# A change to a kernel

A Trainium2 kernel in raw Bass. Each change is traced through the code before it is run; then its result is given, and at the end why.

## The inputs

From the reference program:

~~~python
D_MODEL = 1024
BATCH = 1
SEQ = 128
DEPTH = 2
DEC_BATCH = 1
DEC_SEQ = 256
PAST_LEN = 128
F32 = jnp.float32
NEG = -1e30
GRID_W = 64
HEAD_DIM = 64
SCALE = HEAD_DIM ** -0.5
ROPE_BASE = 10000.0
EPS = 1e-6
HG_HEADS = 4
HG_DK = 64
HG_DV = 64
HG_W = HG_HEADS * HG_DK
HG_CHUNK = 16
WIN_HEADS = 6
WIN_KV = 2
WIN = 128
POOL_GROUPS = 4
POOL_GC = 64
POOL_W = POOL_GROUPS * POOL_GC
POOL_SIZES = (2, 4, 8, 16)
NA_HEADS = 4
NA_KH = 8
NA_KW = 16
NA_QW = 16
NA_SPAN = NA_QW + NA_KW
QBLK = 128
N_BRANCH = 4
BRANCH_W = (HG_W, WIN_HEADS * HEAD_DIM, POOL_W, NA_HEADS * HEAD_DIM)
MIX_W = sum(BRANCH_W)
IN_SIZES = (HG_W, HG_W, HG_W, HG_W, HG_W,
            WIN_HEADS * HEAD_DIM, WIN_KV * HEAD_DIM, WIN_KV * HEAD_DIM,
            POOL_W,
            NA_HEADS * HEAD_DIM, NA_HEADS * HEAD_DIM, NA_HEADS * HEAD_DIM)
IN_COLS = sum(IN_SIZES)
N_EXPERTS = 32
TOP_K = 4
D_EXPERT = 256
D_SHARED = 256
ROUTED_SCALE = 2.5
MOE_BLK = 128
~~~

The reference program's inputs, by name, type and shape:

~~~text
x_prompt: float32 [1, 128, 1024]
x_sample: float32 [1, 256, 1024]
cache_win_k: float32 [1, 2, 128, 2, 64]
cache_win_v: float32 [1, 2, 128, 2, 64]
cache_na_k: float32 [1, 2, 128, 4, 64]
cache_na_v: float32 [1, 2, 128, 4, 64]
state_hgrn: float32 [1, 2, 2, 4, 64, 64]
c: float32 [1, 1024]
c_ctx: float32 [1024]
w_mod: float32 [2, 1024, 6144]
b_mod: float32 [2, 6144]
norm1_g: float32 [2, 1024]
norm2_g: float32 [2, 1024]
w_in: float32 [2, 1024, 2944]
w_mgate: float32 [2, 1024, 4096]
b_mgate: float32 [2, 4096]
hg_lb: float32 [2, 2, 256]
hg_onorm: float32 [2, 64]
win_qn: float32 [2, 64]
win_kn: float32 [2, 64]
win_sink: float32 [2, 6]
pool_w: float32 [2, 4, 64, 64]
pool_scale: float32 [2, 256]
na_qn: float32 [2, 64]
na_kn: float32 [2, 64]
na_rpb: float32 [2, 4, 15, 31]
w_branch: float32 [2, 1152, 1024]
w_out: float32 [2, 1024, 1024]
w_router: float32 [2, 1024, 32]
b_router: float32 [2, 32]
w_eg: float32 [2, 32, 1024, 256]
w_eu: float32 [2, 32, 1024, 256]
w_ed: float32 [2, 32, 256, 1024]
w_sg: float32 [2, 1024, 256]
w_su: float32 [2, 1024, 256]
w_sd: float32 [2, 256, 1024]
~~~

## The kernel

This version passes the check below. Parts that the changes do not touch are left out, as marked.

~~~python
import concourse.bass as bass
from concourse import mybir
from contextlib import ExitStack
F32 = mybir.dt.float32
ALU = mybir.AluOpType
ACT = mybir.ActivationFunctionType
AX = mybir.AxisListType
P = 128
D = 1024
KC = D // P
T = 384
NT = T // P
DEPTH = 2
HD = 64
SCALE = HD ** -0.5
EPS = 1e-6
NEG = -1e30
CH = 16
TC = P // CH
NCH = T // CH
NH = 10
NE = 32
DE = 256
TOPK = 4
ROUTED_SCALE = 2.5
SLOT = KC * 512
NSLOT = 4
NJ = 48
FAR = 1 << 20
U32 = mybir.dt.uint32
I32 = mybir.dt.int32
NBANK = 4
PADU = 416
UPOS = (8, 152, 280)
NATW = 1664
SROW = 26
SM = {}
# ... lines 38 to 42 left out
SMW = _at
CN = {}
# ... lines 45 to 51 left out
CNW = _at
class Cursor:
    def __init__(self, order):
        self.order, self.at = order, 0
    def next(self):
        i = self.order[self.at]
        self.at = (self.at + 1) % len(self.order)
        return i
    def restart(self):
        self.at = 0
SLOT_ORDER = (2, 3, 0, 1) * 4 + 2 * (2, 3, 0, 1, 3, 0) + (2, 3, 0, 1) + (2, 3)
JOB_SLOTS = ((0, 1), (2, 3))
def head_place(i):
    if i < 6:
        g = i // 3
        return i % 3, 3, 0, 64 * g, 768 + 64 * g, 64 * g, 2 + i // 2, 64 * (i % 2)
    h = i - 6
    return 4 + h // 2, 6 + h // 2, 1 + h // 2, 64 * (h % 2), 1408 + 64 * h, 128 + 64 * h, 7 + h // 2, 64 * (h % 2)
BRANCH_CHUNKS = ((0, 1), (2, 3, 4), (5, 6), (7, 8))
PASSES = ((0, 2), (1, 3))
UNITS = 2 * KC
PROJ = [[(1, 0, 128), (1, 128, 128), (1, 256, 128), (1, 384, 128)],
# ... lines 74 to 78 left out
GROUPS = [(b, tr, c0, n, t) for b, groups in enumerate(PROJ) for tr, c0, n in groups
          for t in ((None,) if tr else range(NT))]
EARLY = sum(g[0] < 2 for g in GROUPS)
LATE = (len(GROUPS) - EARLY) // 2
def nat_col(c):
    if c < 1024:
        return c - 768
    return c - 1280 + 256 if c < 1920 else c - 2176 + 896
def build(nc, A, O):
    ctx = ExitStack()
    with ctx:
        def sb(name, shape):
            return ctx.enter_context(nc.sbuf_tensor(name, shape, F32))
        def sem(name):
            return ctx.enter_context(nc.semaphore(name))
# ... lines 94 to 100 left out
        mod_rows = sb("mod_rows", [P, 512])
        uT = sb("uT", [P, 2, PADU])
        yT = sb("yT", [P, 9, T])
        con = sb("con", [P, CNW])
# ... lines 105 to 111 left out
        scT = sb("scT", [P, KC, 2])
        mT = sb("mT", [P, 6, KC, 2])
# ... lines 114 to 121 left out
        def moe(*shape):
            n = shape[0] * (shape[1] if len(shape) > 1 else 1)
            x = sig[0][:, :, :].rearrange("p a b -> p (a b)")[:, lease[0]:lease[0] + n]
            lease[0] += n
            assert lease[0] <= 2 * T
            return x if len(shape) == 1 else x.rearrange("p (a b) -> p a b", b=shape[1])
# ... lines 128 to 132 left out
        def ib(name, shape, dt):
            return ctx.enter_context(nc.sbuf_tensor(name, shape, dt))
# ... lines 135 to 147 left out
        table_d = nc.dram_tensor("job_table", [P * NJ, 2], F32, kind="Internal").ap()
        h2_d = nc.dram_tensor("h2_rows", [T, D], F32, kind="Internal").ap()
        sum_d = nc.dram_tensor("expert_sums", [T, D], F32, kind="Internal").ap()
        arena = sb("arena", [P, 11520])
        used = [0]
        def new_phase():
            used[0] = 0
        def ar(*shape):
            n = 1
            for s in shape:
                n *= s
            a = arena[:, used[0]:used[0] + n]
            used[0] += n
            assert used[0] <= 11520, used[0]
            if len(shape) == 2:
                return a.rearrange("p (a b) -> p a b", b=shape[1])
            if len(shape) == 3:
                return a.rearrange("p (a b c) -> p a b c", b=shape[1], c=shape[2])
            return a
        QE, KE, QX, L, C, DD = (ar(2, T) for _ in range(6))
        S = ar(2, SROW, HD)
        kdN = ar(NT, 256)
        VX = ar(4, TC * HD)
# ... lines 171 to 193 left out
        XG = [ar(D), ar(D)]
        XT = [ar(KC, P), ar(KC, P)]
        Y = [ar(D), ar(D)]
# ... lines 197 to 199 left out
        vb = [ctx.enter_context(nc.psum_tensor(f"vb{i}", [P, 512], F32)) for i in range(NBANK)]
        ab = [ctx.enter_context(nc.psum_tensor(f"ab{i}", [P, 512], F32)) for i in range(NBANK)]
        def c_(name):
            return con[:, CN[name][0]:CN[name][1]]
        def s_(name):
            return sm[:, SM[name][0]:SM[name][1]]
        ident = c_("ident")
# ... lines 207 to 210 left out
        loaded = [sem(f"slot_loaded{i}") for i in range(NSLOT)]
        freed = [sem(f"slot_freed{i}") for i in range(NSLOT)]
        start_in = sem("start_in")
        params_in = sem("params_in")
        mod_rows_ready = sem("mod_rows_ready")
        h_scaled = sem("h_scaled")
        params_fetched = sem("params_fetch_started")
        silu_c_ready = sem("silu_c_ready")
        c_loaded = sem("c_loaded")
        x_ready = sem("x_ready")
        sq_ready = sem("sq_ready")
        h_ready = sem("h_ready")
        root_wanted = sem("root_wanted")
# ... lines 224 to 273 left out
        jobs_sp, jobs_pool, jobs_pe, jobs_act = (sem(f"job_list_ready_{e}") for e in ("sp", "pool", "pe", "act"))
# ... lines 275 to 289 left out
        def head_scales(eng, ops, k):
            c0, qn, kn, nq = ((256, "wqn", "wkn", 6), (896, "nqn", "nkn", 4))[k]
            for t in range(NT):
                X = nat[:, t, c0:c0 + 512].rearrange("p (h d) -> p h d", d=HD)
                ops.tensor_tensor(X, X, small[:, 24 * k + 8 * t:24 * k + 8 * t + 8].unsqueeze(2)
                                  .to_broadcast([P, 8, HD]), ALU.mult)
            eng.drain()
            for t in range(NT):
                X = nat[:, t, c0:c0 + 512].rearrange("p (h d) -> p h d", d=HD)
                for h0, h1, g in ((0, nq, qn), (nq, 8, kn)):
                    ops.tensor_tensor(X[:, h0:h1, :], X[:, h0:h1, :],
                                      s_(g).unsqueeze(1).to_broadcast([P, h1 - h0, HD]), ALU.mult)
        def job_pairs(eng, less=0):
            return eng.value_load(job_count[0:1, less:less + 1], min_val=T * TOPK // P // 2 - less,
                                  max_val=NJ // 2 - 2 - less)
        @block.sync
        def _(sp):
            cur = Cursor(SLOT_ORDER)
            def load(parts, s=None):
                s = cur.next() if s is None else s
                sp.wait_ge(freed[s], 1).then_inc(freed[s], -1)
                for dst, src in parts(slots[s]):
                    sp.dma_start(dst, src).then_inc(loaded[s], 32 // len(parts(slots[s])))
            with sp.Fori(0, DEPTH) as l:
                cur.restart()
                def layer(name):
                    return A[name][bass.ds(l, 1)].rearrange("l a b -> (l a) b")
                def columns(name, b, w=512):
                    load(lambda s: [(s[:, 0:KC * w].rearrange("p (c n) -> p c n", c=KC),
                                     layer(name).rearrange("(p c) n -> p c n", c=KC)[:, :, 512 * b:512 * b + w])])
                for b in range(4):
                    if b == 1:
                        sp.wait_ge(params_fetched, 1).then_inc(params_fetched, -1)
                    columns("w_mod", b)
                for b in range(6):
                    columns("w_in", b, min(512, 2944 - 512 * b))
                for b in range(4, 10):
                    columns("w_mod", b)
                for two in PASSES:
                    for nb in range(4):
                        if nb % 2 == 0:
                            def rows(s):
                                at, parts = 0, []
                                for b in two:
                                    y0, n = BRANCH_CHUNKS[b][0], len(BRANCH_CHUNKS[b])
                                    parts.append((s[:, 512 * at:512 * (at + n)].rearrange("p (c n) -> p c n", c=n),
                                                  layer("w_branch")[P * y0:P * (y0 + n), :].rearrange(
                                                      "(c p) n -> p c n", c=n)[:, :, 256 * nb:256 * nb + 512]))
                                    at += n
                                return parts
                            load(rows)
                        load(lambda s: [(s[:, 2048 * k:2048 * (k + 1)].rearrange("p (c n) -> p c n", c=KC),
                                         layer("w_mgate").rearrange("(p c) n -> p c n", c=KC)[
                                             :, :, D * b + 256 * nb:D * b + 256 * nb + 256])
                                        for k, b in enumerate(two)])
                for half in range(2):
                    load(lambda s: [(s[:, :].rearrange("p (c n) -> p c n", c=4),
                                     layer("w_out")[512 * half:512 * half + 512, :].rearrange("(c p) n -> p c n", c=4))])
                for b in range(10, 12):
                    columns("w_mod", b)
                load(lambda s: [(s[:, :].rearrange("p (c n) -> p c n", c=KC)[:, :, DE * k:DE * k + DE],
                                 layer(w).rearrange("(p c) n -> p c n", c=KC)) for k, w in enumerate(("w_sg", "w_su"))])
                load(lambda s: [(s[:, 0:2048].rearrange("p (c n) -> p c n", c=2),
                                 layer("w_sd").rearrange("(c p) n -> p c n", c=2))])
                def expert_of(j):
                    return sp.value_load(job_expert[0:1, bass.ds(j, 1)], min_val=0, max_val=NE - 1)
                def expert(name, e):
                    return A[name][bass.ds(l * NE + e, 1)].rearrange("l a b -> (l a) b")
                def ups(e, k):
                    load(lambda s: [(s[:, :].rearrange("p (c n) -> p c n", c=KC)[:, :, DE * i:DE * i + DE],
                                     expert(w, e).rearrange("(p c) n -> p c n", c=KC))
                                    for i, w in enumerate(("w_eg", "w_eu"))], JOB_SLOTS[0][k])
                def downs(e, k):
                    load(lambda s: [(s[:, 0:2048].rearrange("p (c n) -> p c n", c=2),
                                     expert("w_ed", e).rearrange("(c p) n -> p c n", c=2))], JOB_SLOTS[1][k])
                sp.wait_ge(jobs_sp, 1).then_inc(jobs_sp, -1)
                ups(expert_of(0), 0)
                ups(expert_of(1), 1)
# ... lines 368 to 373 left out
                downs(expert_of(2 * rounds + 1), 1)
            sp.wait_ge(y_ready, 1).then_inc(y_ready, -1)
            sp.dma_start(O["yT"], xT[:, :, :]).then_inc(y_stored, 16)
            sp.wait_ge(y_stored, 16)
        @block.gpsimd
        def _(pool):
            def gather(j, b):
                pool.wait_ge(xg_free, 1).then_inc(xg_free, -1)
                nc.gpsimd.tensor_copy(rows_of[b][:, :], table[:, bass.ds(j, 1), :].rearrange("p a b -> p (a b)"))
                pool.drain()
                pool.indirect_dma_start(XG[b], None, h2_d, bass.IndirectOffsetOnAxis(ap=rows_of[b][:, 0:1].bitcast(U32), axis=0),
                                        bounds_check=T - 1, oob_is_err=False).then_inc(rows_out, 16)
                pool.drain().then_inc(xg_ready, 1)
            def gather_and_add(jg, ja, b):
                nc.gpsimd.tensor_copy(sums_of[:, :], table[:, bass.ds(ja, 1), :].rearrange("p a b -> p (a b)"))
                nc.gpsimd.tensor_copy(rows_of[b][:, :], table[:, bass.ds(jg, 1), :].rearrange("p a b -> p (a b)"))
                pool.wait_ge(xg_free, 1).then_inc(xg_free, -1)
                pool.wait_ge(yj_ready, 1).then_inc(yj_ready, -1)
                pool.drain()
                pool.indirect_dma_start(XG[b], None, h2_d, bass.IndirectOffsetOnAxis(ap=rows_of[b][:, 0:1].bitcast(U32), axis=0),
                                        bounds_check=T - 1, oob_is_err=False).then_inc(rows_out, 16)
                pool.indirect_dma_start(sum_d, bass.IndirectOffsetOnAxis(ap=sums_of[:, 0:1].bitcast(U32), axis=0), Y[b], None,
                                        bounds_check=T - 1, oob_is_err=False, compute_op=ALU.add).then_inc(sums_out, 16)
                pool.drain().then_inc(xg_ready, 1)
                pool.sem_inc(yj_free, 1)
# ... lines 399 to 426 left out
        def _(pe):
            v, a, sl = Cursor(range(NBANK)), Cursor(range(NBANK)), Cursor(SLOT_ORDER)
            release = []
            def mm(out, lhsT, rhs, start, stop, last=False):
                i = nc.tensor.matmul(out, lhsT, rhs, start=start, stop=stop, skip_group_check=True)
                if release and not last:
                    i.then_inc(freed[release.pop(0)], 1)
                return i
            def group(ring, body):
                b = ring.next()
                banks, full, free = (vb, vfull, vfree) if ring is v else (ab, afull, afree)
                pe.wait_ge(free[b], 1).then_inc(free[b], -1)
                last = body(banks[b])
                last.then_inc(full[b], 1)
            def slot():
                s = sl.next()
                if s in release:
                    flush()
                pe.wait_ge(loaded[s], 32).then_inc(loaded[s], -32)
                return s, slots[s]
            def flush():
                while release:
                    pe.drain().then_inc(freed[release.pop(0)], 1)
            def run(out, pairs, chunks=False):
                for k, (x, y) in enumerate(pairs):
                    if chunks:
                        pe.wait_ge(h_ready, 1).then_inc(h_ready, -1)
                    last = mm(out, x, y, k == 0, k == len(pairs) - 1, k == len(pairs) - 1)
                return last
            def trans(bank, blocks):
                for k, x in enumerate(blocks):
                    last = nc.tensor.transpose(bank[:, P * k:P * k + P], x, ident)
                return last
            def mean_square():
                def squares(o):
                    for c in range(KC):
                        pe.wait_ge(sq_ready, 1).then_inc(sq_ready, -1)
                        last = mm(o[:, 0:T], c_("ones"), sq[:, c, :], c == 0, c == KC - 1, c == KC - 1)
                    return last
                group(a, squares)
            def wview(w, c=KC):
                return w[:, 0:c * (SLOT // c)].rearrange("p (c n) -> p c n", c=c)
            def up(b, x, w):
                pe.wait_ge(vfree[b], 1).then_inc(vfree[b], -1)
                run(vb[b][:, :], [(x(c), wview(w)[:, c, :]) for c in range(KC)]).then_inc(hid_full[b], 1)
            def hidden(b):
                pe.wait_ge(a_ready, 1).then_inc(a_ready, -1)
                group(a, lambda o: trans(o, [aa[b][:, P * f:P * f + P] for f in range(2)]))
            def down(b, w):
                pe.wait_ge(at_ready, 1).then_inc(at_ready, -1)
                wd = w[:, 0:2048].rearrange("p (c n) -> p c n", c=2)
                for n in range(2):
                    pe.wait_ge(vfree[2 + n], 1).then_inc(vfree[2 + n], -1)
                    run(vb[2 + n][:, :], [(aT[b][:, f, :], wd[:, f, 512 * n:512 * n + 512]) for f in range(2)])\
                        .then_inc(vfull[2 + n], 1)
            def turned(b):
                pe.wait_ge(xg_ready, 1).then_inc(xg_ready, -1)
                for g in range(2):
                    group(a, lambda o: trans(o, [XG[b][:, P * c:P * c + P] for c in range(4 * g, 4 * g + 4)]))
            for s in range(NSLOT):
                pe.sem_inc(freed[s], 1)
            pe.wait_ge(silu_c_ready, 1).then_inc(silu_c_ready, -1)
            with pe.Fori(0, DEPTH):
                v.restart(), a.restart(), sl.restart()
                def mod_block(b):
                    s, w = slot()
                    q = 32 * (b % 4)
                    group(a, lambda o: run(o[q:q + 2, :], [(scT[:, c, :], wview(w)[:, c, :]) for c in range(KC)]))
                    release.append(s)
                def mod_turned():
                    pe.wait_ge(mod_rows_ready, 1).then_inc(mod_rows_ready, -1)
                    group(v, lambda o: trans(o, [mod_rows[:, P * n:P * n + P] for n in range(4)]))
                block_slot = {}
                def project(i):
                    b, tr, c0, n, t = GROUPS[i]
                    if b not in block_slot:
                        block_slot[b] = slot()
                    s, w = block_slot[b]
                    width = min(512, 2944 - 512 * b)
                    wv = w[:, 0:KC * width].rearrange("p (c n) -> p c n", c=KC)
                    o0 = c0 - 512 * b
                    if tr:
                        group(a, lambda o: run(o[:, 0:T], [(wv[:, c, o0:o0 + n], hT[:, c, :]) for c in range(KC)],
                                               chunks=i == 0))
                    else:
                        group(v if c0 == 768 else a,
                              lambda o: run(o[:, 0:n], [(hT[:, c, P * t:P * t + P], wv[:, c, o0:o0 + n])
                                                        for c in range(KC)]))
                    if i + 1 == len(GROUPS) or GROUPS[i + 1][0] != b:
                        release.append(s)
                mean_square()
                for b in range(4):
                    mod_block(b)
                mod_turned()
                for i in range(EARLY):
                    project(i)
                pe.wait_ge(vproj_done, 1).then_inc(vproj_done, -1)
                for r in range(2):
                    late = EARLY + LATE * r
                    for i in range(4):
# ... lines 527 to 532 left out
                    for t in ((0, 1, 2), (0, 2, 1))[r]:
                        pe.wait_ge(vx_ready, 1).then_inc(vx_ready, -1)
                        for pr in range(2):
                            def ds(o):
                                for h2 in range(2):
                                    h = 2 * pr + h2
                                    last = mm(o[64 * h2:64 * h2 + 64, :], kdN[:, t, 64 * h:64 * h + 64], VX[:, h, :],
                                              True, True)
                                return last
# ... lines 542 to 546 left out
                            def att(o):
                                for pr in range(2):
                                    last = mm(o[:, P * pr:P * pr + P], KE[64 * h2:64 * h2 + 64, pr, P * t:P * t + P],
                                              QE[64 * h2:64 * h2 + 64, pr, P * t:P * t + P], True, True)
                                return last
                            group(v, att)
                        pe.wait_ge(att_ready, 1).then_inc(att_ready, -1)
                        def out(o):
                            for pr in range(2):
                                for h2 in range(2):
                                    q = slice(64 * h2, 64 * h2 + 64)
                                    h = 2 * pr + h2
                                    mm(o[q, P * pr:P * pr + P], nat[:, t, 64 * h:64 * h + 64], attS[:, h, :], True, False)
                                    for c in range(TC):
                                        n0 = P * t + CH * c
                                        row = TC * t + c + (t > 0) + r
                                        last = mm(o[q, P * pr + CH * c:P * pr + CH * c + CH], S[q, pr, row, :],
                                                  QX[q, pr, n0:n0 + CH], False, c == TC - 1)
                            return last
# ... lines 566 to 574 left out
                    def pmap(o):
                        for h2 in range(2):
                            q = slice(64 * h2, 64 * h2 + 64)
                            mm(o[q, 0:P], poolw[q, k, :], pl[q, k, 8:8 + P], True, True)
                            last = mm(o[q, P:T], poolw[q, k, :], pl[q, k, 152:152 + 256], True, True)
                        return last
# ... lines 581 to 590 left out
                def scores(i):
                    qc, kc, cc, p0 = head_place(i)[:4]
                    q = slice(p0, p0 + 64)
                    group(v, lambda o: mm(o[:, 0:P], qkT[q, qc, 0:P], qkT[q, kc, 0:P], True, True, True))
                    for t in (1, 2):
                        def s(o):
                            mm(o[:, 0:256], qkT[q, qc, P * t:P * t + P], qkT[q, kc, P:T], True, True)
                            return mm(o[:, 256:T], qkT[q, qc, P * t:P * t + P], kcT[q, cc, :], True, True)
                        group(v, s)
                held = {}
                def gated(two, u):
                    nb, k, n = u // 4, u // 2 % 2, u % 2
                    if u % 8 == 0:
                        held["branch"] = slot()
                    if u % 4 == 0:
                        held["gate"] = slot()
                    ys = BRANCH_CHUNKS[two[k]]
                    wm = held["gate"][1][:, 2048 * k:2048 * (k + 1)].rearrange("p (c n) -> p c n", c=KC)
                    wbv = held["branch"][1][:, :].rearrange("p (c n) -> p c n", n=512)
                    at = k * len(BRANCH_CHUNKS[two[0]])
                    col = 256 * (nb % 2) + P * n
                    group(a, lambda o: run(o[:, 0:T], [(wm[:, c, P * n:P * n + P], hT[:, c, :]) for c in range(KC)]))
                    group(v, lambda o: run(o[:, 0:T], [(wbv[:, at + j, col:col + P], yT[:, y, :])
                                                       for j, y in enumerate(ys)]))
                    if u % 4 == 3:
                        release.append(held["gate"][0])
                    if u % 8 == 7:
                        release.append(held["branch"][0])
                pe.wait_ge(yv_ready, 1).then_inc(yv_ready, -1)
                scores(0)
                for i in range(NH):
# ... lines 622 to 629 left out
                    def pv(o):
                        q = slice(op, op + 64)
                        mm(o[q, 0:P], nat[:, 0, vcol:vcol + 64], pT[i % 2][:, 0, :], True, True)
                        for t in (1, 2):
                            k0 = 1 + 3 * (t - 1)
                            last = run(o[q, P * t:P * t + P],
                                       [(nat[:, 1, vcol:vcol + 64], pT[i % 2][:, k0, :]),
                                        (nat[:, 2, vcol:vcol + 64], pT[i % 2][:, k0 + 1, :]),
                                        (vc[:, ccol:ccol + 64], pT[i % 2][:, k0 + 2, :])])
                        return last
                    group(a, pv)
                for u in range(NH, UNITS):
                    gated(PASSES[0], u)
                pe.wait_ge(ya_ready, 1).then_inc(ya_ready, -1)
                for u in range(UNITS):
                    gated(PASSES[1], u)
                flush()
                pe.wait_ge(merged_ready, 1).then_inc(merged_ready, -1)
                wo = [slot(), slot()]
                for c in range(KC):
                    group(v, lambda o: run(o[:, 0:T], [(wview(wo[k // 4][1], 4)[:, k % 4, c:D:KC], merged[:, k, :])
                                                       for k in range(KC)]))
                release.extend([wo[0][0], wo[1][0]])
# ... lines 653 to 655 left out
                def router(o):
                    for t in range(NT):
                        last = run(o[:, NE * t:NE * t + NE], [(hT[:, c, P * t:P * t + P], wr[:, c, :]) for c in range(KC)],
                                   chunks=t == 0)
                    return last
# ... lines 661 to 663 left out
                def places(o):
                    for t in range(NT):
                        run(o[:, NE * t:NE * t + NE],
                            [(c_("ones"), chosen[:, u, :]) for u in range(t)] + [(c_("before"), chosen[:, t, :])])
                    return run(o[:, NE * NT:NE * NT + NE], [(c_("ones"), chosen[:, u, :]) for u in range(NT)])
# ... lines 669 to 689 left out
                def job_slot(s):
                    pe.wait_ge(loaded[s], 32).then_inc(loaded[s], -32)
                    return s
                def job_up(b):
                    pe.wait_ge(xt_ready, 1).then_inc(xt_ready, -1)
                    s = job_slot(JOB_SLOTS[0][b])
                    up(b, lambda c: XT[b][:, c, :], slots[s])
                    release.append(s)
                def job_down(b):
                    s = job_slot(JOB_SLOTS[1][b])
                    down(b, slots[s])
                    release.append(s)
                def job_turn(b):
                    hidden(b)
                    turned(b)
# ... lines 705 to 729 left out
        def _(act):
            a = Cursor(range(NBANK))
            f = nc.scalar.activation
            def empty(body):
                b = a.next()
                act.wait_ge(afull[b], 1).then_inc(afull[b], -1)
                body(ab[b]).then_inc(afree[b], 1)
            def tell(s):
                act.drain().then_inc(s, 1)
            for b in range(NBANK):
                act.sem_inc(afree[b], 1)
            act.dma_start(cT[:, :, :], A["cT"]).then_inc(c_loaded, 16)
            act.dma_start(xT[:, :, :], A["xT"]).then_inc(start_in, 16)
            act.dma_start(con[:, :], A["con"]).then_inc(start_in, 16)
            act.wait_ge(c_loaded, 16).then_inc(c_loaded, -16)
            f(scT[:, :, :], cT[:, :, :], ACT.Silu)
            tell(silu_c_ready)
            with act.Fori(0, DEPTH) as l:
                a.restart()
                for dst, name in ((sm[:, :], "sm"), (kcT[:, :, :].rearrange("p a b -> p (a b)"), "kcT"),
                                  (vc[:, :], "vc"), (s0[:, :, :].rearrange("p a b -> p (a b)"), "s0"),
                                  (poolw[:, :, :].rearrange("p a b -> p (a b)"), "poolw")):
                    act.dma_start(dst, A[name][bass.ds(l, 1)].rearrange("l p n -> (l p) n")).then_inc(params_in, 16)
                act.dma_start(wr[:, :, :], A["w_router"][bass.ds(l, 1)].rearrange("l (p c) n -> (l p) c n", c=KC))\
                    .then_inc(params_in, 16)
                act.sem_inc(params_fetched, 1)
                def squares():
                    for c in range(KC):
                        act.wait_ge(x_ready, 1).then_inc(x_ready, -1)
                        f(sq[:, c, :], xT[:, c, :], ACT.Square).then_inc(sq_ready, 1)
                def root():
                    empty(lambda o: f(rstd[:, :], o[:, 0:T], ACT.Sqrt, bias=c_("eps"), scale=1.0 / D))
                    tell(root_ready)
                def shift(k):
                    for c in range(KC):
                        act.wait_ge(h_scaled, 1).then_inc(h_scaled, -1)
                        f(hT[:, c, 0:P], hT[:, c, 0:P], ACT.Identity, bias=mT[:, 3 * k, c, 0:1])
                        f(hT[:, c, P:T], hT[:, c, P:T], ACT.Identity, bias=mT[:, 3 * k, c, 1:2]).then_inc(h_ready, 1)
                squares()
                root()
                act.wait_ge(f_ready, 1).then_inc(f_ready, -1)
                act.dma_start(table_d.rearrange("(p j) w -> p (j w)", j=NJ), table[:, :, :].rearrange("p a b -> p (a b)"))\
                    .then_inc(table_cleared, 16)
                f(lbw[:, 1:3, :], lbw[:, 1:3, :], ACT.Exp).then_inc(logf_ready, 1)
                def mod_row(b):
                    q = 32 * (b % 4)
                    empty(lambda o: f(mod_rows[q:q + 2, :], o[q:q + 2, :], ACT.Copy))
                for b in range(4):
                    mod_row(b)
                tell(mod_rows_ready)
                shift(0)
                for dst, fn in ((qT, ACT.Copy), (sig[0], ACT.Sigmoid), (sig[1], ACT.Sigmoid)):
                    for pr in range(2):
                        empty(lambda o: f(dst[:, pr, :], o[:, 0:T], fn))
                tell(gates_in)
                def projected(i):
                    _, tr, c0, n, t = GROUPS[i]
                    if c0 in (1024, 1152):
                        empty(lambda o: f(gT[:, (c0 - 1024) // P, :], o[:, 0:T], ACT.Silu))
                    elif tr:
                        k = (c0 - 1920) // P
                        def padded(o):
                            f(uT[:, k, 8:8 + P], o[:, 0:P], ACT.Copy)
                            return f(uT[:, k, 152:152 + 256], o[:, P:T], ACT.Copy)
                        empty(padded)
                    else:
                        empty(lambda o: f(nat[:, t, nat_col(c0):nat_col(c0) + n], o[:, 0:n], ACT.Copy))
# ... lines 797 to 825 left out
                act.wait_ge(root_wanted, 1).then_inc(root_wanted, -1)
                f(small[:, 0:48], small[:, 0:48], ACT.Sqrt, bias=c_("eps"), scale=1.0 / HD).then_inc(root_ready, 1)
                act.wait_ge(bias_wanted, 1).then_inc(bias_wanted, -1)
                for h in range(4):
# ... lines 830 to 849 left out
                def exps(i):
                    act.wait_ge(exp_wanted, 1).then_inc(exp_wanted, -1)
                    s, k = sP[i % 2], 8 * (i % 2)
                    for t, (c0, n) in enumerate(((0, P), (P, T), (P + T, T))):
                        f(s[:, c0:c0 + n], s[:, c0:c0 + n], ACT.Exp, bias=sbig[:, k + t:k + t + 1],
                          accum_out=sbig[:, 16 + k + t:16 + k + t + 1])
                    f(sbig[:, 32 + k:32 + k + 3], sbig[:, k:k + 3], ACT.Exp, bias=s_("sink")[:, i:i + 1])
                    tell(exp_ready)
                def gates(two, u):
                    act.wait_ge(gb_free, 1).then_inc(gb_free, -1)
                    col = two[u // 2 % 2] * KC + 2 * (u // 4) + u % 2
                    empty(lambda o: f(gb[u % 2], o[:, 0:T], ACT.Sigmoid, bias=s_("bmg")[:, col:col + 1]))
                    tell(gb_ready)
                exps(0)
                for i in range(NH):
# ... lines 865 to 868 left out
                    if i + 1 < NH:
                        exps(i + 1)
                    gates(PASSES[0], i)
                    yc, op = head_place(i)[6:]
                    empty(lambda o: f(yT[op:op + 64, yc, :], o[op:op + 64, 0:T], ACT.Copy))
                tell(ya_ready)
                for u in range(NH, UNITS):
                    gates(PASSES[0], u)
                for u in range(UNITS):
                    gates(PASSES[1], u)
                squares()
                root()
                shift(1)
                mod_row(10)
                mod_row(11)
                tell(mod_rows_ready)
                empty(lambda o: f(sc[:, :, :], o[:, 0:NT * NE].rearrange("p (a b) -> p a b", b=NE), ACT.Sigmoid))
                tell(sc_ready)
# ... lines 887 to 892 left out
                def silus(b):
                    act.wait_ge(hid_full[b], 1).then_inc(hid_full[b], -1)
                    f(si[b], vb[b][:, 0:DE], ACT.Silu).then_inc(si_ready, 1)
                def transposed(b):
                    empty(lambda o: f(aT[b], o[:, 0:DE].rearrange("p (a b) -> p a b", b=P), ACT.Copy))
                    tell(at_ready)
                def turned(b):
                    for g in range(2):
                        empty(lambda o: f(XT[b][:, 4 * g:4 * g + 4, :], o[:, :].rearrange("p (a b) -> p a b", b=P), ACT.Copy))
                    act.drain().then_inc(xt_ready, 1)
                    tell(xg_free)
# ... lines 904 to 924 left out
        def _(dve):
            v = Cursor(range(NBANK))
            vec = nc.vector
            def settle():
                dve.drain()
            def tell(s):
                dve.drain().then_inc(s, 1)
            def empty(body):
                b = v.next()
                dve.wait_ge(vfull[b], 1).then_inc(vfull[b], -1)
                body(vb[b]).then_inc(vfree[b], 1)
            for b in range(NBANK):
                dve.sem_inc(vfree[b], 1)
            dve.sem_inc(fin_stored, 16)
            for b in range(2):
                dve.sem_inc(gb_free, 1)
            vec.memset(mod_rows[:, :], 0.0)
            vec.memset(sbr[:, :, :], NEG)
            for b in range(2):
                dve.sem_inc(xg_free, 1)
                dve.sem_inc(yj_free, 1)
            dve.wait_ge(start_in, 32).then_inc(start_in, -32)
            for t in range(NT):
                vec.tensor_copy(entry[:, t, :, 0].bitcast(U32), c_("token")[:, t:t + 1].to_broadcast([P, TOPK]))
            dve.drain().then_inc(x_ready, KC)
            with dve.Fori(0, DEPTH) as l:
                v.restart()
                vec.memset(uT[:, :, :], 0.0)
                vec.memset(table[:, :, 0].bitcast(I32), FAR)
                vec.memset(table[:, :, 1], 0.0)
                dve.wait_ge(params_in, 96).then_inc(params_in, -96)
                lbr = s_("lb").rearrange("p (a b) -> p a b", b=4)
                mx, e0, e1, su, c1, lbv = (lbw[:, k, :] for k in range(6))
                vec.tensor_tensor(mx, lbr[:, 0, :], lbr[:, 1, :], ALU.max)
# ... lines 959 to 974 left out
                settle()
                vec.tensor_copy(lbl[:, 0, :], lb[:, bass.ds(l, 1), :].rearrange("p a b -> p (a b)"))
                settle()
                vec.tensor_scalar(lbl[:, 1, :], lbl[:, 0, :], -1.0, 1.0, ALU.mult, ALU.add)
                def modulated(b0, n):
                    def add(o):
                        rows = o[:, :].rearrange("p (n x) -> p n x", x=P)
                        for b in range(b0, b0 + n):
                            q, at = 32 * (b % 4), 4 * (b % 2)
                            bias = s_("bmod")[:, 8 * b:8 * b + 8].rearrange("p (a g) -> p a g", g=2)
                            last = vec.tensor_tensor(mT[:, b // 2, at:at + 4, :], rows[:, :, q:q + 2], bias, ALU.add)
                        return last
                    empty(add)
                def scales(k):
                    settle()
                    vec.scalar_tensor_tensor(modA[:, k, :, :], mT[:, 3 * k + 1, :, :], 1.0,
                                             s_(("g1", "g2")[k]).unsqueeze(2).to_broadcast([P, KC, 2]), ALU.add, ALU.mult)
                def inverse_root():
                    dve.wait_ge(root_ready, 1).then_inc(root_ready, -1)
                    vec.reciprocal(rstd[:, :], rstd[:, :])
                    settle()
                def norm(k):
                    for c in range(KC):
                        for g, (t0, t1) in enumerate(((0, P), (P, T))):
                            last = vec.scalar_tensor_tensor(hT[:, c, t0:t1], xT[:, c, t0:t1], modA[:, k, c, g:g + 1],
                                                            rstd[:, t0:t1], ALU.mult, ALU.mult)
                        last.then_inc(h_scaled, 1)
                inverse_root()
                modulated(0, 4)
                scales(0)
                settle()
                norm(0)
                for t in range(NT):
                    empty(lambda o: vec.tensor_copy(nat[:, t, 0:256], o[:, 0:256]))
                tell(vproj_done)
                dve.wait_ge(gates_in, 1).then_inc(gates_in, -1)
# ... lines 1011 to 1020 left out
                    vec.tensor_tensor_scan(flat(C), c_("first"), flat(L), 0.0, ALU.mult, ALU.add)
# ... lines 1022 to 1128 left out
                for t in range(NT):
                    X = nat[:, t, 256:768]
                    if t > 0:
                        R = tmp[:, 0:512]
# ... lines 1133 to 1144 left out
                        X = R
# ... lines 1146 to 1175 left out
                def normalised(i):
                    dve.wait_ge(exp_ready, 1).then_inc(exp_ready, -1)
                    s, k = sP[i % 2], 8 * (i % 2)
                    vec.tensor_tensor(sbig[:, 48:51], sbig[:, 16 + k:19 + k], sbig[:, 32 + k:35 + k], ALU.add)
                    settle()
                    vec.reciprocal(sbig[:, 52:55], sbig[:, 48:51])
                    settle()
                    for t, (c0, n) in enumerate(((0, P), (P, T), (P + T, T))):
                        vec.tensor_scalar(s[:, c0:c0 + n], s[:, c0:c0 + n], sbig[:, 52 + t:53 + t], None, ALU.mult)
                    tell(p_ready)
                def gated(p, u):
                    m, g = merged[:, 2 * (u // 4) + u % 2, :], gb[u % 2]
                    dve.wait_ge(gb_ready, 1).then_inc(gb_ready, -1)
                    if p == 0 and u // 2 % 2 == 0:
                        empty(lambda o: vec.tensor_tensor(m, o[:, 0:T], g, ALU.mult))
                    else:
                        empty(lambda o: vec.tensor_tensor(g, o[:, 0:T], g, ALU.mult))
                        settle()
                        vec.tensor_tensor(m, m, g, ALU.add)
                    tell(gb_free)
# ... lines 1196 to 1200 left out
                        normalised(i + 1)
                    gated(0, i)
                dve.wait_ge(s_free, 1).then_inc(s_free, -1)
                dve.wait_ge(s_free, 1).then_inc(s_free, -1)
                for u in range(NH, UNITS):
                    gated(0, u)
                for u in range(UNITS):
                    gated(1, u)
                tell(merged_ready)
                def residual(s):
                    for c in range(KC):
                        def add(o):
                            vec.scalar_tensor_tensor(xT[:, c, 0:P], o[:, 0:P], mT[:, s, c, 0:1], xT[:, c, 0:P],
                                                     ALU.mult, ALU.add)
                            return vec.scalar_tensor_tensor(xT[:, c, P:T], o[:, P:T], mT[:, s, c, 1:2], xT[:, c, P:T],
                                                            ALU.mult, ALU.add)
                        empty(add)
                        tell(x_ready)
# ... lines 1219 to 1299 left out
                def weighted(b, g):
                    dve.wait_ge(si_ready, 1).then_inc(si_ready, -1)
                    vec.scalar_tensor_tensor(aa[b], vb[b][:, DE:2 * DE], g, si[b], ALU.mult, ALU.mult)\
                        .then_inc(vfree[b], 1)
                    tell(a_ready)
                def out_rows(dst):
                    for n in range(2):
                        dve.wait_ge(vfull[2 + n], 1).then_inc(vfull[2 + n], -1)
                        vec.tensor_copy(dst[:, 512 * n:512 * n + 512], vb[2 + n][:, :]).then_inc(vfree[2 + n], 1)
# ... lines 1309 to 1315 left out
                def job_rows(b):
                    dve.wait_ge(yj_free, 1).then_inc(yj_free, -1)
                    out_rows(Y[b])
                    tell(yj_ready)
# ... lines 1320 to 1331 left out
_OUTS = [("yT", (P, KC, T)), ("wk", (DEPTH, P, 128)), ("wv", (DEPTH, P, 128)), ("nk", (DEPTH, P, 256)),
# ... lines 1333 to 1335 left out
    con = np.zeros((P, CNW), np.float32)
    def put(name, x):
        con[:, CN[name][0]:CN[name][1]] = np.asarray(x, np.float32).reshape(P, -1)
# ... lines 1339 to 1366 left out
        for at, n in ((8, P), (152, 256)):
# ... lines 1368 to 1379 left out
def kernel(**inputs):
# ... lines 1381 to 1384 left out
    L_ = DEPTH
    def pc(x):
        return x.reshape(x.shape[:-1] + (P, KC))
    def cp(x):
        return np.swapaxes(x.reshape(x.shape[:-1] + (-1, P)), -1, -2)
    def rows(x):
        return np.broadcast_to(x[:, None, :], (L_, P, x.shape[-1]))
    x = np.concatenate([a["x_prompt"][0], a["x_sample"][0]], axis=0)
# ... lines 1393 to 1399 left out
    h["sm"] = np.concatenate([
        pc(a["norm1_g"]), pc(a["norm2_g"]),
        np.repeat(bm.reshape(L_, P, 48), 2, axis=-1),
        cp(a["b_mgate"]),
        np.tile(a["hg_onorm"], (1, 2))[:, :, None],
# ... lines 1405 to 1420 left out
    arrays, A, O = {}, {}, {}
    for k, arr in h.items():
        arr = np.ascontiguousarray(arr)
        arrays["in_" + k] = arr
        A[k] = nc.dram_tensor("in_" + k, arr.shape, mybir.dt.from_np(arr.dtype), kind="ExternalInput").ap()
    for k, shape in _OUTS:
        O[k] = nc.dram_tensor("out_" + k, shape, F32, kind="ExternalOutput").ap()
# ... lines 1428 to 1436 left out
~~~

## The check

Each version is built for the chip and then run in the instruction-level simulator with its race detector on. The run must end, and the outputs must be finite and agree with the reference within bounds. A version can fail by a data race, a semaphore race, a deadlock, NaN or inf, wrong values, a read of memory that it has not written, or a refusal by the build. The simulator fills memory that was never written with NaN and refuses most reads of bytes that still belong to an earlier tile. The race detector takes semaphore waits and drains, with what follows from them, as order. Queue order serves between TensorE's matmuls and transposes, except in the row-tile case below; on another engine it does not order a compute instruction's write after an earlier compute instruction's read, whatever the distance. It also counts as data races, when nothing orders them, two engines on one PSUM bank and 32-partition quadrant, reads included; two matmuls from different row tiles of one tiling mode into one bank and quadrant; and two Pool instructions in which different Q7 cores both read or both write the same 16 partitions, the cores being counted from each operand's start partition. A wait on an engine's compute instruction covers its earlier compute instructions. Most reads of SBUF or PSUM bytes last written under another tensor's name are refused, padding included.

## Change 1, to the kernel above

~~~diff
--- before.py
+++ after.py
@@ -59,7 +59,7 @@
         return i
     def restart(self):
         self.at = 0
-SLOT_ORDER = (2, 3, 0, 1) * 4 + 2 * (2, 3, 0, 1, 3, 0) + (2, 3, 0, 1) + (2, 3)
+SLOT_ORDER = (2, 3, 0, 1) * 3 + 2 * ((2, 3, 0, 1, 3, 0) + (2, 3, 0, 1)) + (2, 3)
 JOB_SLOTS = ((0, 1), (2, 3))
 def head_place(i):
     if i < 6:
@@ -214,6 +214,7 @@
         params_in = sem("params_in")
         mod_rows_ready = sem("mod_rows_ready")
         h_scaled = sem("h_scaled")
+        rows_cleared = sem("mod_rows_cleared")
         params_fetched = sem("params_fetch_started")
         silu_c_ready = sem("silu_c_ready")
         c_loaded = sem("c_loaded")
@@ -299,6 +300,9 @@
                 for h0, h1, g in ((0, nq, qn), (nq, 8, kn)):
                     ops.tensor_tensor(X[:, h0:h1, :], X[:, h0:h1, :],
                                       s_(g).unsqueeze(1).to_broadcast([P, h1 - h0, HD]), ALU.mult)
+        assert DEPTH == 2
+        def if_next(eng, l):
+            return eng.Fori(0, DEPTH - 1 - l)
         def job_pairs(eng, less=0):
             return eng.value_load(job_count[0:1, less:less + 1], min_val=T * TOPK // P // 2 - less,
                                   max_val=NJ // 2 - 2 - less)
@@ -310,22 +314,27 @@
                 sp.wait_ge(freed[s], 1).then_inc(freed[s], -1)
                 for dst, src in parts(slots[s]):
                     sp.dma_start(dst, src).then_inc(loaded[s], 32 // len(parts(slots[s])))
+            def columns(name, l, b, w=512):
+                load(lambda s: [(s[:, 0:KC * w].rearrange("p (c n) -> p c n", c=KC),
+                                 A[name][bass.ds(l, 1)].rearrange("l (p c) n -> (l p) c n", c=KC)[
+                                     :, :, 512 * b:512 * b + w])])
+            for b in range(4):
+                columns("w_mod", 0, b)
             with sp.Fori(0, DEPTH) as l:
                 cur.restart()
                 def layer(name):
                     return A[name][bass.ds(l, 1)].rearrange("l a b -> (l a) b")
-                def columns(name, b, w=512):
-                    load(lambda s: [(s[:, 0:KC * w].rearrange("p (c n) -> p c n", c=KC),
-                                     layer(name).rearrange("(p c) n -> p c n", c=KC)[:, :, 512 * b:512 * b + w])])
-                for b in range(4):
+                for b in range(6):
                     if b == 1:
                         sp.wait_ge(params_fetched, 1).then_inc(params_fetched, -1)
-                    columns("w_mod", b)
-                for b in range(6):
-                    columns("w_in", b, min(512, 2944 - 512 * b))
+                    columns("w_in", l, b, min(512, 2944 - 512 * b))
                 for b in range(4, 10):
-                    columns("w_mod", b)
+                    columns("w_mod", l, b)
                 for two in PASSES:
+                    if two == PASSES[1]:
+                        with if_next(sp, l):
+                            for b in range(4):
+                                columns("w_mod", DEPTH - 1, b)
                     for nb in range(4):
                         if nb % 2 == 0:
                             def rows(s):
@@ -346,7 +355,7 @@
                     load(lambda s: [(s[:, :].rearrange("p (c n) -> p c n", c=4),
                                      layer("w_out")[512 * half:512 * half + 512, :].rearrange("(c p) n -> p c n", c=4))])
                 for b in range(10, 12):
-                    columns("w_mod", b)
+                    columns("w_mod", l, b)
                 load(lambda s: [(s[:, :].rearrange("p (c n) -> p c n", c=KC)[:, :, DE * k:DE * k + DE],
                                  layer(w).rearrange("(p c) n -> p c n", c=KC)) for k, w in enumerate(("w_sg", "w_su"))])
                 load(lambda s: [(s[:, 0:2048].rearrange("p (c n) -> p c n", c=2),
@@ -485,17 +494,21 @@
                     group(a, lambda o: trans(o, [XG[b][:, P * c:P * c + P] for c in range(4 * g, 4 * g + 4)]))
             for s in range(NSLOT):
                 pe.sem_inc(freed[s], 1)
+            def mod_block(b):
+                s, w = slot()
+                q = 32 * (b % 4)
+                group(a, lambda o: run(o[q:q + 2, :], [(scT[:, c, :], wview(w)[:, c, :]) for c in range(KC)]))
+                release.append(s)
+            def mod_turned():
+                pe.wait_ge(mod_rows_ready, 1).then_inc(mod_rows_ready, -1)
+                group(v, lambda o: trans(o, [mod_rows[:, P * n:P * n + P] for n in range(4)]))
             pe.wait_ge(silu_c_ready, 1).then_inc(silu_c_ready, -1)
-            with pe.Fori(0, DEPTH):
+            for b in range(4):
+                mod_block(b)
+            mod_turned()
+            flush()
+            with pe.Fori(0, DEPTH) as l:
                 v.restart(), a.restart(), sl.restart()
-                def mod_block(b):
-                    s, w = slot()
-                    q = 32 * (b % 4)
-                    group(a, lambda o: run(o[q:q + 2, :], [(scT[:, c, :], wview(w)[:, c, :]) for c in range(KC)]))
-                    release.append(s)
-                def mod_turned():
-                    pe.wait_ge(mod_rows_ready, 1).then_inc(mod_rows_ready, -1)
-                    group(v, lambda o: trans(o, [mod_rows[:, P * n:P * n + P] for n in range(4)]))
                 block_slot = {}
                 def project(i):
                     b, tr, c0, n, t = GROUPS[i]
@@ -515,9 +528,6 @@
                     if i + 1 == len(GROUPS) or GROUPS[i + 1][0] != b:
                         release.append(s)
                 mean_square()
-                for b in range(4):
-                    mod_block(b)
-                mod_turned()
                 for i in range(EARLY):
                     project(i)
                 pe.wait_ge(vproj_done, 1).then_inc(vproj_done, -1)
@@ -640,6 +650,12 @@
                     group(a, pv)
                 for u in range(NH, UNITS):
                     gated(PASSES[0], u)
+                flush()
+                with if_next(pe, l):
+                    for b in range(4):
+                        mod_block(b)
+                    mod_turned()
+                    flush()
                 pe.wait_ge(ya_ready, 1).then_inc(ya_ready, -1)
                 for u in range(UNITS):
                     gated(PASSES[1], u)
@@ -744,6 +760,13 @@
             act.wait_ge(c_loaded, 16).then_inc(c_loaded, -16)
             f(scT[:, :, :], cT[:, :, :], ACT.Silu)
             tell(silu_c_ready)
+            def mod_row(b):
+                q = 32 * (b % 4)
+                empty(lambda o: f(mod_rows[q:q + 2, :], o[q:q + 2, :], ACT.Copy))
+            act.wait_ge(rows_cleared, 1).then_inc(rows_cleared, -1)
+            for b in range(4):
+                mod_row(b)
+            tell(mod_rows_ready)
             with act.Fori(0, DEPTH) as l:
                 a.restart()
                 for dst, name in ((sm[:, :], "sm"), (kcT[:, :, :].rearrange("p a b -> p (a b)"), "kcT"),
@@ -771,12 +794,6 @@
                 act.dma_start(table_d.rearrange("(p j) w -> p (j w)", j=NJ), table[:, :, :].rearrange("p a b -> p (a b)"))\
                     .then_inc(table_cleared, 16)
                 f(lbw[:, 1:3, :], lbw[:, 1:3, :], ACT.Exp).then_inc(logf_ready, 1)
-                def mod_row(b):
-                    q = 32 * (b % 4)
-                    empty(lambda o: f(mod_rows[q:q + 2, :], o[q:q + 2, :], ACT.Copy))
-                for b in range(4):
-                    mod_row(b)
-                tell(mod_rows_ready)
                 shift(0)
                 for dst, fn in ((qT, ACT.Copy), (sig[0], ACT.Sigmoid), (sig[1], ACT.Sigmoid)):
                     for pr in range(2):
@@ -874,6 +891,10 @@
                 tell(ya_ready)
                 for u in range(NH, UNITS):
                     gates(PASSES[0], u)
+                with if_next(act, l):
+                    for b in range(4):
+                        mod_row(b)
+                    tell(mod_rows_ready)
                 for u in range(UNITS):
                     gates(PASSES[1], u)
                 squares()
@@ -939,6 +960,7 @@
             for b in range(2):
                 dve.sem_inc(gb_free, 1)
             vec.memset(mod_rows[:, :], 0.0)
+            tell(rows_cleared)
             vec.memset(sbr[:, :, :], NEG)
             for b in range(2):
                 dve.sem_inc(xg_free, 1)
@@ -947,6 +969,18 @@
             for t in range(NT):
                 vec.tensor_copy(entry[:, t, :, 0].bitcast(U32), c_("token")[:, t:t + 1].to_broadcast([P, TOPK]))
             dve.drain().then_inc(x_ready, KC)
+            def mod_part(b):
+                return mT[:, b // 2, 4 * (b % 2):4 * (b % 2) + 4, :]
+            def mod_row(o, b):
+                q = 32 * (b % 4)
+                return o[:, :].rearrange("p (n x) -> p n x", x=P)[:, :, q:q + 2]
+            def modulated_first():
+                def copies(o):
+                    for b in range(4):
+                        last = vec.tensor_copy(mod_part(b), mod_row(o, b))
+                    return last
+                empty(copies)
+            modulated_first()
             with dve.Fori(0, DEPTH) as l:
                 v.restart()
                 vec.memset(uT[:, :, :], 0.0)
@@ -978,11 +1012,9 @@
                 vec.tensor_scalar(lbl[:, 1, :], lbl[:, 0, :], -1.0, 1.0, ALU.mult, ALU.add)
                 def modulated(b0, n):
                     def add(o):
-                        rows = o[:, :].rearrange("p (n x) -> p n x", x=P)
                         for b in range(b0, b0 + n):
-                            q, at = 32 * (b % 4), 4 * (b % 2)
                             bias = s_("bmod")[:, 8 * b:8 * b + 8].rearrange("p (a g) -> p a g", g=2)
-                            last = vec.tensor_tensor(mT[:, b // 2, at:at + 4, :], rows[:, :, q:q + 2], bias, ALU.add)
+                            last = vec.tensor_tensor(mod_part(b), mod_row(o, b), bias, ALU.add)
                         return last
                     empty(add)
                 def scales(k):
@@ -1000,7 +1032,8 @@
                                                             rstd[:, t0:t1], ALU.mult, ALU.mult)
                         last.then_inc(h_scaled, 1)
                 inverse_root()
-                modulated(0, 4)
+                first = mT[:, 0:2, :, :].rearrange("p a b g -> p (a b g)")
+                vec.tensor_tensor(first, first, s_("bmod")[:, 0:32], ALU.add)
                 scales(0)
                 settle()
                 norm(0)
@@ -1204,6 +1237,8 @@
                 dve.wait_ge(s_free, 1).then_inc(s_free, -1)
                 for u in range(NH, UNITS):
                     gated(0, u)
+                with if_next(dve, l):
+                    modulated_first()
                 for u in range(UNITS):
                     gated(1, u)
                 tell(merged_ready)
~~~

### Trace

1. Hunks in order.
- `SLOT_ORDER`: the first four `w_mod` entries move behind the first pass's six entries; the length stays 34.
- New semaphore `rows_cleared`.
- `if_next(eng, l)`: `Fori(0, DEPTH - 1 - l)`, one trip at l=0.
- SP: `columns` takes the layer; four `w_mod` loads before the loop; the `params_fetched` wait moves to `w_in` b=1; four loads of layer 1 between the passes.
- PE: `mod_block` ×4, `mod_turned`, `flush` before the loop and again inside `if_next`; removed after `mean_square`. Touches `ab`, `vb`, `slots`, `freed`, `mod_rows_ready`.
- ACT: `mod_row` ×4 before the loop behind `rows_cleared`, and inside `if_next`.
- DVE: `tell(rows_cleared)`; `modulated_first` copies `vb` into `mT[:, 0:2]` before the loop and inside `if_next`; the bias is added in place at the layer's start.

2. Slot sequence. New order: 12 entries (6 `w_in`, 6 `w_mod` 4..9), then (2,3,0,1,3,0), (2,3,0,1), (2,3,0,1,3,0), (2,3,0,1), (2,3). In use order: pass 0, next-layer mod, pass 1, `w_out` ×2 with `w_mod` 10 and 11, shared expert. Total 12+6+4+6+4+2 = 34. Python traces the `if_next` body once, so `cur` and `sl` both advance by four whether or not it runs. The pre-loop uses entries 0..3 = 2,3,0,1 on both engines, then `restart()`. The sequences agree. `w_in` blocks now sit in 2,3,0,1,2,3 as before (old entries 4..9 were the same), and `w_mod` 4..9 in 0,1,2,3,0,1 as before.

3. Releases across the runtime branch. `release` is a trace-time list. Could a release be emitted inside the `if_next` body? After `gated(PASSES[0], 15)` the list holds gate slot 0 and branch slot 1; the added `flush()` before `with if_next` empties it outside the body. Inside, each `mod_block`'s first `mm` frees the previous slot and the closing `flush()` frees slot 1. Before the loop, `flush()` does the same, so the loop body starts with an empty list. If the body were skipped, SP would go from pass 0 to pass 1: branch in slot 2 (freed after u=7), gate 3 (after u=11), 0 and 1 (flush). Every `freed` is back at 1 on both paths.

4. Ring `a`. The body takes four groups on PE and four `empty` calls on ACT, a full turn of NBANK=4, so both cursors stand where they stood. The pre-loop uses banks 0..3, then `restart()`. Each group waits `afree[b]`, each `empty` waits `afull[b]`. Four groups left the layer's start on both engines, which leaves later bank numbers unchanged. Paired.

5. Ring `v`. The body takes one group. With bank k in the body, pass 1 continues at k+1 on both PE and DVE. A skip of bank k by both would cost nothing, as the handshake is per bank (`vfree[b]`, `vfull[b]`). One group left the start and one came after pass 0, so from pass 1 onward the cursor equals the old one; the fixed-bank uses in `up` and `down` see the same positions. Before that point all banks shift by one on both engines alike. Pre-loop: `vb[0]`, emptied by `modulated_first`, which increments `vfree[0]` before the loop's first `v` group can pass its wait.

6. Deadlock at start? PE needs `silu_c_ready` (ACT, after `c_loaded`) and `loaded[2,3,0,1]`; the pre-loop loads wait only on `freed`. ACT needs `rows_cleared`, given by DVE early with no prior wait. `mod_turned` needs `mod_rows_ready`, then `vfree[0]`. DVE reaches `modulated_first` after `start_in` and `x_ready`. ACT then enters its loop, increments `params_fetched` once per layer, and SP consumes it once per layer. No cycle forms.

7. Deadlock in the middle? PE: pass 0, body, wait `ya_ready`. ACT gave `ya_ready` before the remaining `gates(PASSES[0], u)`. ACT's `gates` need `gb_free` from DVE's `gated(0, u)`, all ahead of DVE's body. ACT's body needs only `afull`; DVE's needs `vfull` from `mod_turned`. The orders match on all three engines.

8. `ident` before the loop. `mod_turned` reads `con`, loaded under `start_in`. Which wait orders it? Formerly PE passed `mean_square`, waiting `sq_ready`, which follows `x_ready`, which follows DVE's `start_in` wait. That block now comes after the pre-loop `mod_turned`. The waits PE has before these transposes:
- `silu_c_ready`: ACT's drain after `c_loaded`, which counts only the `cT` DMA.
- `loaded[s]`: SP's DMAs.
- `afree`, `mod_rows_ready`: ACT, which has waited `c_loaded`, `rows_cleared`, `afull`.
- `vfree[0]`: `dve.sem_inc(vfree[b], 1)` at DVE's very start.

`tell(rows_cleared)` stands directly after the `mod_rows` memset, ahead of `dve.wait_ge(start_in, 32)`. So no semaphore wait on `start_in` precedes the read of `ident`.

9. Do ACT's drains close it? ACT issues `act.dma_start(con[:, :], A["con"])` and afterwards runs `tell(silu_c_ready)`, which is `act.drain().then_inc(s, 1)`. The Trainium skill, "PSUM — Partial Sum Buffer", says a drain waits for the engine to go idle. "DMA: Bandwidth & Descriptors" says the transfer runs on the separate DMA engines and that the order a kernel has is the completion semaphore. The code itself uses a drain as DMA completion: `pool.indirect_dma_start(XG[b], ...)`, then `pool.drain().then_inc(xg_ready, 1)`, and `turned` reads `XG` after `xg_ready` alone, with no printed wait on `rows_out` in `gather`. Since `turned` has no other printed wait and that version is free of races, the printed lines show a drain on the issuing engine counting as order for its DMAs on Pool. The `con` DMA is issued before ACT's drain, and PE waits `silu_c_ready` before any `mod_block`. On that reading `ident` is ordered; whether it extends to ACT's queue the Trainium skill does not say, and a doubt remains.

10. `mod_rows`. The memset precedes ACT's first write through `rows_cleared`: one increment, one wait. In the body, ACT overwrites rows that the previous `mod_turned` read. That transpose precedes `mod_block` on PE in queue order, and ACT waits `afull` from the later matmul, which covers earlier ones. The later `mod_row(10)` is covered likewise. `mod_rows_ready` is consumed each time before ACT can raise it again, since the next `mod_row` needs a later PE group.

11. `mT[:, 0:2]` overwritten at l=0 mid-layer. Readers: `scales(0)` on DVE, followed by `settle()`; ACT's `shift(0)` reads `mT[:, 0]`, and its `h_ready` or any later `gb_ready`, waited by DVE in `gated`, orders it. Later readers use index 2 and up: `residual(s)`, `shift(1)` at 3, `scales(1)` at 4. The arguments of `residual` are left out. No printed reader of 0 or 1 remains after the copy.

12. The in-place add. `first` flattens (2, 8, 2) to 32 columns; block b lands at offset 16·(b//2) + 8·(b%2) = 8b, matching `bmod[:, 8b:8b+8]`. It reads what the copies wrote: several `settle()` calls lie between, including the one in `inverse_root`. `scales(0)` opens with `settle()`. `sm` is covered by `params_in`, and at l=1 holds layer 1's bias. Values agree. All operands are fp32, one PSUM input at most, and `scT` does not depend on the layer.

13. `if_next` passes a register expression as the bound, which is 0 at l=1. If `Fori` ran its body once regardless, all four engines would do so together and only rewrite unread `mT` entries. `bass.ds(l, 1)` with a constant selects layer 0 or 1 legally.

14. Weighing. Slots, rings, semaphore counts and values all balance. The riskiest new access is the pre-loop transpose's read of `ident`, which lost its `start_in` chain and rests on `tell(silu_c_ready)`, a drain issued after the `con` DMA. If the detector does not take that drain as covering the DMA, a data race on `con` comes first. The forecast is a pass, with that race as the alternative.

Verdict before the run: it passes the check (chance of passing: 62 in 100).

### Result

The version failed with a data race.

~~~text
RaceCondition: Single-core race (core 0)
READ(con) without proper synchronization with prior op WRITE(con) that updates None to 32, but this READ only waited on None >= 0. The prior op is SDMA packets on HWDGE queue of Activation (qActDynamicHW) engines 0,1,2,3,4,5,6,7,8,9,10,11,12,13,14,15 (#2 on engine 0).
Prior Instruction I-2671 : ACT DMACopy out=[dt.float32@con_set:[[3516, 128], [1, 3516]]] in=[dt.float32@in_con_set:[[3516, 128], [1, 3516]]] queue=qActDynamicHW mode=Copy oob_is_err=True cce_op=AluOpType.bypass single_packet=False ant_dge_precooked=True  update:S[start_in]+=16
Current Instruction I-737 :  PE Matmult out=[dt.float32@vb0_set:[[512, 128], [1, 128]]] in=[dt.float32@con_set:[[3516, 128], [1, 128]], dt.float32@mod_rows_set:[[512, 128], [1, 128]]] start_tensor_calc=True stop_tensor_calc=True is_transpose=True tile_size=(128, 128) tile_position=(0, 0) 
~~~

## Trying a fix

Step 8 found it: I-737, the pre-loop transpose into `vb0`, reads `ident` in `con`, written by I-2671 under `start_in`, without a chain from DVE's wait for 32. Step 9's drain gives no cover. `rows_cleared` must follow that wait, so that `mod_rows_ready` carries it to PE.

~~~diff
--- before.py
+++ after.py
@@ -961,5 +961,4 @@
                 dve.sem_inc(gb_free, 1)
             vec.memset(mod_rows[:, :], 0.0)
-            tell(rows_cleared)
             vec.memset(sbr[:, :, :], NEG)
             for b in range(2):
@@ -967,4 +966,5 @@
                 dve.sem_inc(yj_free, 1)
             dve.wait_ge(start_in, 32).then_inc(start_in, -32)
+            tell(rows_cleared)
             for t in range(NT):
                 vec.tensor_copy(entry[:, t, :, 0].bitcast(U32), c_("token")[:, t:t + 1].to_broadcast([P, TOPK]))
~~~

DVE now raises `rows_cleared` after `start_in` reached 32; ACT waits for it before `mod_row`, and PE waits for `mod_rows_ready` before the transpose, so the read of `con` follows the DMA. The memset is still covered by the drain. No count changes, and ACT issues both `start_in` DMAs before it waits for `rows_cleared`, so no cycle forms. The remaining risk is a second fault in the `if_next` body or the left-out lines. Chance of passing: 84 in 100.

The patched version passed the check.

The pass confirms the cause and the patch cures the fault. The patched version was not run on a chip. ACT's first `mod_row` now also waits for `xT`, which neither it nor the transpose reads. PE's four `mod_block` groups before the loop still have no wait on `start_in` ahead of them. "`rows_cleared` must follow that wait" is too strong: a separate semaphore, raised by DVE after its `start_in` wait and awaited by PE before `mod_turned()`, would also serve.

## Why change 1 failed

The rule is in the Trainium skill, "DMA: Bandwidth & Descriptors": a DMA is ordered by its completion semaphore at the full increment. Before the change, `mean_square()` stood ahead of `mod_turned()`, and its `sq_ready` followed `x_ready`, raised after DVE's `start_in` wait. A chip is exposed too: nothing holds the transpose until `ident` has landed, so `mT` could be wrong when the load is late (not run).

The trace in hindsight. Step 8 found the fault exactly; step 9 dismissed it: "the printed lines show a drain on the issuing engine counting as order for its DMAs on Pool", then "On that reading `ident` is ordered". It carried a pattern of Pool's software-generated indirect DMAs over to a hardware-generated DMA on ACT's queue, although the same step had cited the rule on completion semaphores. That rule covers this DMA on ACT's queue, so step 9 was also wrong to leave that queue open. The printed code pointed the other way: ACT itself runs `act.wait_ge(c_loaded, 16)` before reading `cT`, and the load of `con` counts on `start_in`, for which DVE waits. Step 14 should have ranked the race first. Steps 2 and 8 hold.

To carry over. When a block is hoisted ahead of the waits that used to precede it, follow each operand it reads that a DMA issued from ACT or SP loaded, constants such as the identity included, back to a wait on that DMA's completion semaphore. A drain on ACT after it issued the DMA is not such a wait.
